# A change to a kernel

A Trainium2 kernel in raw Bass. Each change is traced through the code before it is run; then its result is given, and at the end why.

## The inputs

From the reference program:

~~~python
D_MODEL = 1024
BATCH = 1
SEQ = 512
DEPTH = 1
HEAD_DIM = 64
DIFF_HEADS = 4
DIFF_VDIM = 2 * HEAD_DIM
DIFF_WIDTH = DIFF_HEADS * DIFF_VDIM
DIL_HEADS = 4
DIL_WIDTH = DIL_HEADS * HEAD_DIM
DIL_WINDOWS = (128, 512, 2048)
DIL_DILATIONS = (1, 4, 16)
DIL_NKEYS = DIL_WINDOWS[0] // DIL_DILATIONS[0] + 1
MEM_HEADS = 4
MEM_WIDTH = MEM_HEADS * HEAD_DIM
N_MEM = 256
D_MIX = DIFF_WIDTH + DIL_WIDTH + MEM_WIDTH
C_DIFF_Q = 0
C_DIFF_K = C_DIFF_Q + DIFF_WIDTH
C_DIFF_V = C_DIFF_K + DIFF_WIDTH
C_DIL_Q = C_DIFF_V + DIFF_WIDTH
C_DIL_K = C_DIL_Q + DIL_WIDTH
C_DIL_V = C_DIL_K + DIL_WIDTH
C_MEM_Q = C_DIL_V + DIL_WIDTH
D_IN = C_MEM_Q + MEM_WIDTH
Q_BLOCK = 128
DIL_Q_BLOCK = 64
N_EXPERTS = 32
TOP_K = 4
D_FF = D_MODEL
SWIGLU_ALPHA = 1.702
SWIGLU_LIMIT = 7.0
MOE_BLOCK = 256
NORM_EPS = 1e-5
kernel_name = "hymba_diff_dilated_mem_moe_block"
_drawn_inputs = setup_inputs
def setup_inputs(seed: int = 0) -> dict:
    key = jax.random.key(seed)
    ks = jax.random.split(key, 18)
    f32 = jnp.float32
    def nrm(k, shape, scale):
        return jax.random.normal(k, shape, f32) * scale
    return {
        "x": nrm(ks[0], (BATCH, SEQ, D_MODEL), 1.0),
        "mem": nrm(ks[1], (BATCH, N_MEM, D_MODEL), 1.0),
        "attn_norm_g": 1.0 + nrm(ks[2], (DEPTH, D_MODEL), 0.02),
        "mem_norm_g": 1.0 + nrm(ks[3], (DEPTH, D_MODEL), 0.02),
        "w_in": nrm(ks[4], (DEPTH, D_MODEL, D_IN), D_MODEL ** -0.5),
        "diff_lambda_qk": nrm(ks[5], (DEPTH, 4, HEAD_DIM), 0.1),
        "diff_subln_g": 1.0 + nrm(ks[6], (DEPTH, DIFF_VDIM), 0.02),
        "w_mem_kv": nrm(ks[7], (DEPTH, D_MODEL, 2 * MEM_WIDTH), D_MODEL ** -0.5),
        "w_out": nrm(ks[8], (DEPTH, D_MIX, D_MODEL), D_MIX ** -0.5),
        "ffn_norm_g": 1.0 + nrm(ks[9], (DEPTH, D_MODEL), 0.02),
        "w_router": nrm(ks[10], (DEPTH, D_MODEL, N_EXPERTS), D_MODEL ** -0.5),
        "b_router": nrm(ks[11], (DEPTH, N_EXPERTS), 0.01),
        "w_gate_up": nrm(ks[12], (DEPTH, N_EXPERTS, D_MODEL, 2 * D_FF), D_MODEL ** -0.5),
        "b_gate_up": nrm(ks[13], (DEPTH, N_EXPERTS, 2 * D_FF), 0.01),
        "w_down": nrm(ks[14], (DEPTH, N_EXPERTS, D_FF, D_MODEL), D_FF ** -0.5),
        "b_down": nrm(ks[15], (DEPTH, N_EXPERTS, D_MODEL), 0.01),
        "final_norm_g": 1.0 + nrm(ks[16], (D_MODEL,), 0.02),
    }
def setup_inputs(seed=0):
    import zlib
    import numpy as np
    out = dict(_drawn_inputs(seed))
    spreads = {}
    factors = {'mem_norm_g': 6.366,
     'b_gate_up': 23.871,
     'b_down': 27.567,
     'final_norm_g': 8.171,
     'diff_lambda_qk': 3.029,
     'diff_subln_g': 6.07,
     'ffn_norm_g': 3.053,
     'b_router': 4.22}
    for name, (base, spread) in spreads.items():
        noise = np.random.default_rng([zlib.crc32(name.encode()), seed]).standard_normal(out[name].shape)
        drawn = base * np.exp(spread * noise) if base else spread * noise
        out[name] = __import__('jax').numpy.asarray(drawn.astype(out[name].dtype))
    for name, factor in factors.items():
        out[name] = (out[name] * factor).astype(out[name].dtype)
    return out
~~~

## The kernel

This version passes the check below. Parts that the changes do not touch are left out, as marked.

~~~python
import math
from contextlib import ExitStack
import numpy as np
import concourse.bass as bass
from concourse import mybir
F32 = mybir.dt.float32
F32R = mybir.dt.float32r
I32 = mybir.dt.int32
U32 = mybir.dt.uint32
ALU = mybir.AluOpType
ACT = mybir.ActivationFunctionType
AX_X = mybir.AxisListType.X
P = 128
D = 1024
KT = D // P
S = 512
NT = S // P
MEM = 256
DH = 64
HEADS = 4
DIL = ((128, 1), (512, 4), (2048, 16))
E = 32
TOPK = 4
FF = 1024
LIMIT = 7.0
ALPHA = 1.702
SIG_LIMIT = 1.0 / (1.0 + math.exp(-ALPHA * LIMIT))
EPS = 1e-5
LAM_INIT = 0.8 - 0.6 * math.exp(-0.3 * 0)
# ... lines 30 to 32 left out
HALF = KT // 2 * UC
PHASE_A_UNITS = 8
MAX_BLOCKS = 48
MAX_LOOPS = 46
NO_ROW = 2 * TOPK * S
C_IDENT, C_TRI, C_ONES, C_IOTA = 0, P, 2 * P, 3 * P
C_TOK = 4 * P
C_ROWMOD = C_TOK + NT
C_FIRST = C_ROWMOD + 1
N_CONST = C_FIRST + 2 * NT
# ... lines 43 to 73 left out
def hymba_layer(nc, x, mem, attn_norm_g, mem_norm_g, w_in, diff_lambda_qk, diff_subln_g, w_mem_kv,
# ... lines 75 to 79 left out
    h_dram = nc.dram_tensor("normed_rows", (S, D), F32).ap()
# ... lines 81 to 89 left out
    with ExitStack() as ctx:
        def sb(name, shape, dt):
            return ctx.enter_context(nc.sbuf_tensor(name, shape, dt))
        def sem(name):
            return ctx.enter_context(nc.semaphore(name))
        raw = sb("raw", [P, 6, HALF], F32)
        w_hi = sb("w_hi", [P, 4, HALF], F32R)
        w_lo = sb("w_lo", [P, 4, HALF], F32R)
        R = sb("turned", [P, 2 * KT * S], F32R)
        F = sb("arena", [P, 15360], F32)
        cst = sb("cst", [P, N_CONST], F32)
        gains = sb("gains", [P, 3 * KT + 1], F32)
        stat = sb("stat", [P, 8, 8], F32)
        nrm = sb("nrm", [P, 4, 16], F32)
        lamw = sb("lamw", [P, 8], F32)
        gu_psum = ctx.enter_context(nc.psum_tensor("gu_bank", [P, 4 * 512], F32))
        psum = [gu_psum[:, i * 512:(i + 1) * 512] for i in range(4)]
        turn_psum = ctx.enter_context(nc.psum_tensor("turn_bank", [P, 2 * 512], F32))
        psum += [turn_psum[:, i * 512:(i + 1) * 512] for i in range(2)]
        end_psum = ctx.enter_context(nc.psum_tensor("bank", [P, 2 * 512], F32))
# ... lines 110 to 113 left out
        rank_psum, count_psum = psum[4][:, 0:NT * E], psum[5][:, 0:E]
        first_psum, tab_psum = psum[6][:, 0:2], psum[5][:, 0:2 * MAX_BLOCKS]
        exp_psum = psum[5][:, 2 * MAX_BLOCKS:3 * MAX_BLOCKS]
        pair_turn = turn_psum[:, :].rearrange("p (j s) -> p j s", j=2)
        ident = cst[:, C_IDENT:C_IDENT + P]
        tri = cst[:, C_TRI:C_TRI + P]
        ones = cst[:, C_ONES:C_ONES + P]
        iota = cst[:, C_IOTA:C_IOTA + P]
        g_attn, g_mem, g_ffn = (gains[:, i * KT:(i + 1) * KT] for i in range(3))
# ... lines 123 to 128 stand in the diff
            if half == 15:
                return R[:, 0:HALF], R[:, KT * S:KT * S + HALF]
            slot = half - 11 if 12 <= half < 15 else half % 4
            return w_hi[:, slot, :], w_lo[:, slot, :]
        xr = F[:, 0:4096].rearrange("p (t d) -> p t d", t=NT)
        x1 = [F[:, d0:d0 + D] for d0 in (2 * D, 3 * D, 0, D)]
# ... lines 135 to 137 left out
        gain_rows = F[0:3 * KT + 1, 14592:14592 + P]
        qk = F[:, 0:7168].rearrange("p (i s) -> p i s", i=14)
        dil_v = F[:, 7168:8192].rearrange("p (t n) -> p t n", t=NT)
        mem_v = F[:, 8192:8704].rearrange("p (t n) -> p t n", t=2)
# ... lines 142 to 146 left out
        xn = F[:, 4096:8192].rearrange("p (t d) -> p t d", t=NT)
        hT = raw[:, 4, :].rearrange("p (i k s) -> p i k s", i=2, k=KT)
        g_row = F[:, 12288:13312]
# ... lines 150 to 167 left out
        chosen_sum = small(2 * E).rearrange("p (i e) -> p i e", i=2)
        first_key = small(NT)
        chosen = small(NT * E).rearrange("p (t e) -> p t e", t=NT)
# ... lines 171 to 183 left out
        first_hot = F[:, 8192:8704].rearrange("p (t s) -> p t s", t=NT)
# ... lines 185 to 188 left out
        end_turned, past_end = F[0:E, 15008:15009], F[0:E, 15016:15016 + MAX_BLOCKS]
# ... lines 190 to 196 left out
        idx_gather = F[:, 15000:15001].bitcast(I32)
# ... lines 198 to 203 left out
        h_row = F[:, 4096:5120]
# ... lines 205 to 212 left out
        hx, lx = (R[:, i * D:(i + 1) * D].rearrange("p (k s) -> p k s", k=KT) for i in (0, 1))
        ha, la = (R[:, i * D:(i + 1) * D].rearrange("p (k s) -> p k s", k=KT) for i in (2, 3))
        bias = R[:, 4 * D:5 * D]
        pick = R[:, 7 * D:7 * D + P]
        gains_turned, gains_ready = sem("gains_turned"), sem("gains_ready")
# ... lines 218 to 220 left out
        hi_ready, lo_ready, half_used = sem("hi_ready"), sem("lo_ready"), sem("half_used")
        dve_seq = sem("dve_seq")
        squares = sem("squares")
        normed = sem("normed")
        turn_in, turn_hi, turn_lo = sem("turn_in"), sem("turn_hi"), sem("turn_lo")
        proj_in, proj_out = sem("proj_in"), sem("proj_out")
        lam_dots, lam_exp, lam_ready = sem("lam_dots"), sem("lam_exp"), sem("lam_ready")
        sc_ready, max_done, exp_done, prob_ready = (
            sem(n) for n in ("sc_ready", "max_done", "exp_done", "prob_ready"))
        pt_in, pt_out, mix_lo, pv_done, out_done, rows_normed = (
            sem(n) for n in ("pt_in", "pt_out", "mix_lo", "pv_done", "out_done", "rows_normed"))
        x_again, wo_in, wo_done = [sem(f"x_again{i}") for i in range(2)], sem("wo_in"), sem("wo_done")
        rows_out = sem("rows_out")
# ... lines 234 to 241 stand in the diff
        bias_in_s, bias_ready = sem("bias_in_s"), sem("bias_ready")
        idx_ready, h_in, y_sent = (sem(n) for n in ("idx_ready", "h_in", "y_sent"))
        xtp_done, xhi_ready, xlo_ready = sem("xtp_done"), sem("xhi_ready"), sem("xlo_ready")
        atp_done, ahi_ready, alo_ready = sem("atp_done"), sem("ahi_ready"), sem("alo_ready")
        pick_ready = sem("pick_ready")
        map_ready, map_in, map_out, part_in, part_added = (
            sem(n) for n in ("map_ready", "map_in", "map_out", "part_in", "part_added"))
# ... lines 249 to 251 left out
        gf_in, fin_sum, fin_out, tail_go = sem("gf_in"), sem("fin_sum"), sem("fin_out"), sem("tail_go")
# ... lines 253 to 264 left out
        STEPS = len(tasks) + LAG_V
# ... lines 266 to 279 left out
        N_DENSE = 13
# ... lines 281 to 302 left out
        LAST_PV = STEPS - 3
# ... lines 304 to 334 left out
        GU, DN = KT, KT // 2
# ... lines 336 to 339 left out
        def _(sp):
            sp.dma_start(mr, mem_rows).then_inc(mem_in, 16)
            sp.dma_start(cst[:, :], const).then_inc(const_in, 16)
            for i, g in enumerate((attn_norm_g, mem_norm_g, ffn_norm_g)):
                sp.dma_start(gain_rows[i * KT:(i + 1) * KT, :], g.rearrange("o (k p) -> (o k) p", p=P)).then_inc(gains_in, 16)
            sp.dma_start(gain_rows[3 * KT:, :], diff_subln_g).then_inc(gains_in, 16)
            def first_phase(half):
                u, k0 = (half // 2, half % 2 * (KT // 2)) if half < 12 else out_halves[half - 12]
# ... lines 348 to 356 stand in the diff
                if half == 3:
                    sp.dma_start(pos, postab.rearrange("h p u -> p h u")).then_inc(pos_in, 16)
            sp.wait_ge(sc_ready, N_DIFF)
            sp.dma_start(F[:, 2 * D:4 * D].rearrange("p (t d) -> p t d", t=2), x_rows[:, 0:2, :]).then_inc(x_again[0], 16)
            sp.wait_ge(pt_in, turned[("mix", 0, NT - 1)] + 1)
            sp.dma_start(F[:, 0:2 * D].rearrange("p (t d) -> p t d", t=2), x_rows[:, 2:4, :]).then_inc(x_again[1], 16)
            def gate_up(e, k, i, free=None):
                if free is not None:
                    sp.wait_ge(lo_ready, free)
                sp.dma_start(raw[:, i % 6, :].rearrange("p (e n) -> p e n", e=1),
                             gu_dram[bass.ds(e, 1), :, k, :]
                             .rearrange("e p n -> p e n")).then_inc(raw_in[i % 6], 16)
# ... lines 369 to 373 left out
            for k in range(4):
                gate_up(0, k, k, 13 + k)
            sp.wait_ge(mix_lo, 2 * NT)
# ... lines 377 to 383 stand in the diff
            sp.wait_ge(lg_in, NT)
            gate_up(0, 4, 4)
            sp.wait_ge(exp_ready, 1)
            loops = sp.value_load(loops_i[0:1, :], min_val=E - 1, max_val=MAX_LOOPS)
# ... lines 388 to 420 left out
        def _(pool):
# ... lines 422 to 425 left out
            pool.wait_ge(max_done, real[("dil", 1, NT - 1)] + 1)
# ... lines 427 to 437 stand in the diff
                    pool.dma_start(bias_in[r0:r0 + E, :].rearrange("e (c n) -> e c n", c=2),
                                   b_gate_up[0].rearrange("e (c g n) -> g e c n", c=2, g=2)[g]).then_inc(bias_in_s, 16)
            pool.wait_ge(exp_ready, 1)
            loops = pool.value_load(loops_i[0:1, :], min_val=E - 1, max_val=MAX_LOOPS)
            def gather(column, n):
                n = n if isinstance(n, int) else pool.snap(n)
                pool.tensor_copy(idx_gather, tok_i[:, column]).then_inc(idx_ready, 1)
                pool.wait_ge(idx_ready, n)
                pool.sem_inc(gather_go, 1)
# ... lines 447 to 453 stand in the diff
                pool.dma_start(b_dn[t * E:(t + 1) * E, :], b_down[0]).then_inc(gf_in, 16)
            pool.tensor_copy(idx_scatter, y_row_i[:, bass.ds(loops, 1)]).then_inc(idx_ready, 1)
            pool.wait_ge(idx_ready, 2)
            pool.wait_ge(row_zero, 2)
            pool.indirect_dma_start(y_dram, bass.IndirectOffsetOnAxis(idx_scatter, 0), y_row, None,
                                    bounds_check=TOPK * S - 1, oob_is_err=False).then_inc(y_sent, 16)
            def scatter(b, n_idx):
                copied, rows, sent = pool.snap(n_idx), pool.snap(b + 2), pool.snap(b * 16 + 32)
# ... lines 462 to 466 left out
                pool.indirect_dma_start(y_dram, bass.IndirectOffsetOnAxis(idx_scatter, 0), y_row, None,
                                        bounds_check=TOPK * S - 1, oob_is_err=False).then_inc(y_sent, 16)
            with pool.Fori(1, loops) as b:
                pool.wait_ge(xtp_done, b + 1)
                gather(bass.ds(b + 1, 1), b * 2 + 1)
# ... lines 472 to 484 stand in the diff
            def hi_a(half):
                hi(half, split_home(half)[0], raw[:, half % 4, :], raw_in[half % 4], 16 * (half // 4 + 1))
            def turned_half(t, q, src):
                a.wait_ge(ht_in, 2 * t + q + 1)
                if t >= 2:
                    a.wait_ge(lg_in, t - 1)
                a.activation(hT[:, t % 2, 4 * q:4 * q + 4, :], src.rearrange("p (k s) -> p k s", k=4),
                             ACT.Copy).then_inc(ht_act, 1)
# ... lines 493 to 497 left out
            def hi_m(i, b=None):
                half, value = 16 + i, raw_value(i)
                hi(half if b is None else (b - 1) * 12 + half, w_hi[:, half % 4, :], raw[:, i % 6, :],
                   raw_in[i % 6], value if b is None else (b - 1) * 32 + value)
            def mean_square(src, col):
                a.activation(junk, src, ACT.Square, scale=1.0 / math.sqrt(D),
                             accum_out=nrm[:, 0, col:col + 1]).then_inc(squares, 1)
            a.wait_ge(mem_in, 16)
            for t in range(2):
                if t:
# ... lines 508 to 540 stand in the diff
            for n in range(4, N_DENSE):
                if n % 4 == 0:
                    hi_a(n // 2 + 2)
                    hi_a(n // 2 + 3)
                proj_evac(n, *dsts[n - 4])
            for i in range(STEPS):
# ... lines 547 to 591 left out
                if i in SPLIT_HI:
                    if SPLIT_HI[i] < 16:
                        hi_a(SPLIT_HI[i])
                    else:
                        hi_m(SPLIT_HI[i] - 16)
            square_rows(2, slice(0, D), 2, X1_DONE[2])
# ... lines 598 to 612 stand in the diff
                a.activation(into[:, 4 * q:4 * q + 4, :],
                             psum[6 + q][:, :].rearrange("p (k s) -> p k s", k=4), ACT.Copy).then_inc(ahi_ready, 1)
            def sigmoid(n):
                a.wait_ge(prod_ready, n)
                a.activation(sig_t, gu_psum[:, :].rearrange("p (i two) -> p two i", two=2)[:, 0, :], ACT.Sigmoid,
                             scale=ALPHA).then_inc(sig_ready, 1)
            def y_out(used, column, sent, bank=4):
                a.wait_ge(half_used, used)
                a.wait_ge(y_sent, sent)
                for c in range(2):
                    ins = a.activation(y_row[:, c * 512:(c + 1) * 512], psum[bank + c][:, :], ACT.Copy,
                                       scale=gate_t[:, column])
# ... lines 625 to 639 stand in the diff
                a.activation(y_row[:, c * 512:(c + 1) * 512], cst[:, 0:512], ACT.Copy, scale=0.0).then_inc(row_zero, 1)
            a.wait_ge(exp_ready, 1)
            loops = a.value_load(loops_i[0:1, :], min_val=E - 1, max_val=MAX_LOOPS)
# ... lines 643 to 681 left out
        def _(v):
            seq = [0]
            def link(ins):
                seq[0] += 1
                ins.then_inc(dve_seq, 1)
                v.wait_ge(dve_seq, seq[0])
# ... lines 688 to 701 left out
            def lo(half, home, raw_ap):
                v.wait_ge(hi_ready, half + 1)
                v.tensor_tensor(home[1], raw_ap, home[0].bitcast(F32), ALU.subtract).then_inc(lo_ready, 1)
            def lo_a(half):
                lo(half, split_home(half), raw[:, half % 4, :])
            def lo_m(i, b=None):
# ... lines 708 to 727 stand in the diff
                link(v.tensor_tensor_reduce(lam_in[:, 2 * j, :], lam_in[:, 2 * j, :], lam_in[:, 2 * j + 1, :],
                                            1.0, 0.0, ALU.mult, ALU.add, lamw[:, j:j + 1]))
            v.tensor_copy(lamw[:, 6:8], lamw[:, 0:2]).then_inc(lam_dots, 1)
            v.wait_ge(squares, 2 + NT)
# ... lines 732 to 748 stand in the diff
                r = real[t]
# ... lines 750 to 812 left out
            def turned_half(t, src):
                v.wait_ge(ht_in, 2 * t + 2)
                if t >= 2:
                    v.wait_ge(lg_in, t - 1)
                v.tensor_copy(hT[:, t % 2, 4:8, :], src.rearrange("p (k s) -> p k s", k=4)).then_inc(ht_dve, 1)
# ... lines 818 to 823 left out
            def choose_experts(t0, t1):
                n = t1 - t0
                link(v.tensor_copy(top_f[:, t0:t1, :], top_i[:, t0:t1, :]))
# ... lines 827 to 834 stand in the diff
                if (k, c) == (0, 0) and t % 2 == 0:
# ... lines 836 to 838 left out
                v.tensor_tensor(half_row, psum[BANK["out", j]], half_row, ALU.add).then_inc(wo_done, 1)
            for i in range(ALL_STEPS):
# ... lines 841 to 849 left out
                if i == LAST_PV + 2:
                    turned_half(2, psum[3])
                if i == LAST_PV + 3:
                    v.wait_ge(g_row_in, 16)
# ... lines 854 to 859 stand in the diff
                    combine(task(i - 1))
# ... lines 861 to 868 left out
                    finish(task(i - LAG_V))
# ... lines 870 to 883 stand in the diff
            route_top(3)
# ... lines 885 to 906 stand in the diff
            for j in (2, 3):
                link(v.scalar_tensor_tensor(out=n_blk, in0=count, scalar=float(P * j), in1=n_blk,
# ... lines 909 to 929 left out
            v.tensor_tensor(blk_hot[:, :, 1, :], blk_hot[:, :, 2, :],
                            gate_e.rearrange("p t k -> p (t k)").unsqueeze(2).to_broadcast([P, pairs, MAX_BLOCKS]),
# ... lines 932 to 938 stand in the diff
            def read_table():
                v.wait_ge(tab_in, 1)
                link(v.tensor_scalar(y_row_i, tab_psum[:, 0:MAX_BLOCKS], float(NO_ROW), None, ALU.add))
                link(v.tensor_copy(gate_t, tab_psum[:, MAX_BLOCKS:2 * MAX_BLOCKS]))
# ... lines 943 to 948 stand in the diff
                v.tensor_copy(loops_i, n_blk[:, 0:1]).then_inc(exp_ready, 1)
                v.wait_ge(exp_ready, 1)
            def split_biases():
                v.wait_ge(bias_in_s, 64)
                v.wait_ge(half_used, 16)
                up_bias = bias_in.rearrange("p (i two) -> p two i", two=2)[:, 1, :]
                link(v.tensor_scalar(up_bias, up_bias, 1.0, None, ALU.add))
                link(v.tensor_copy(bias, bias_in))
# ... lines 957 to 966 stand in the diff
                                high[:, 4 * q:4 * q + 4, :].bitcast(F32), ALU.subtract).then_inc(alo_ready, 1)
            def choose(into, ready, column):
                v.tensor_scalar(into, cst[:, C_ROWMOD:C_ROWMOD + 1].to_broadcast([P, P]), exp_f[:, column], None,
                                ALU.is_equal).then_inc(ready, 1)
            def clamp(n):
# ... lines 972 to 975 left out
                v.scalar_tensor_tensor(out=up_t, in0=pairs[:, 0, :], scalar=LIMIT, in1=up_t, op0=ALU.min,
                                       op1=ALU.mult).then_inc(prod_ready, 1)
            def activate(n, turns):
                v.wait_ge(sig_ready, n)
                if turns is not None:
# ... lines 981 to 1003 stand in the diff
            with v.Fori(1, loops) as b:
# ... lines 1005 to 1064 left out
        def _(pe):
            def three(bank, a, b, first=False, last=False):
                pe.matmul(bank, a[0], b[0], start=first, stop=False)
                pe.matmul(bank, a[0], b[1], start=False, stop=False)
                return pe.matmul(bank, a[1], b[0], start=False, stop=last)
            def w_part(slot, c0, c1):
                return w_hi[:, slot, c0:c1], w_lo[:, slot, c0:c1]
# ... lines 1072 to 1077 stand in the diff
                    if k % 4 == 0:
# ... lines 1079 to 1087 stand in the diff
                if part != 0:
                    ins.then_inc(half_used if is_last else proj_in, 1)
            def project_out(j):
                t, k, c = OUTS[j]
                half = 12 + 2 * k + c
# ... lines 1093 to 1100 left out
            def turn_x1(t, q, bank):
                pe.wait_ge(wo_done, X1_DONE[t] - 1 + q)
                for k in range(4):
                    c0 = (4 * q + k) * P
                    ins = pe.transpose(bank[:, k * P:(k + 1) * P], x1[t][:, c0:c0 + P], ident)
                ins.then_inc(ht_in, 1)
# ... lines 1107 to 1114 stand in the diff
                        ins = pe.matmul(bank, hT[:, t % 2, k, :], w_rt[:, k, :], start=k == 0, stop=k == KT - 1)
                ins.then_inc(lg_in, 1)
            def fill(kind, n, part):
# ... lines 1118 to 1124 left out
                    turn_x1(0, n, psum[BANK[kind, n]])
                else:
# ... lines 1127 to 1152 stand in the diff
                t = task(i)
                if is_real(t):
                    kind, h, qb = t
                    r = real[t]
                    if r == N_DIFF:
                        pe.wait_ge(proj_out, 20)
# ... lines 1159 to 1229 left out
            pe.wait_ge(out_done, NR)
            turn_x1(3, 0, psum[0])
# ... lines 1232 to 1272 stand in the diff
                pe.wait_ge(pick_ready, n_pick)
                for c in range(4):
                    rows = slice(c % 2 * 2 * E, (c % 2 + 1) * 2 * E)
# ... lines 1276 to 1278 left out
            def turn_rows(n_h):
                pe.wait_ge(h_in, n_h)
                for k in range(KT):
                    ins = pe.transpose(psum[6 + k // 4][:, k % 4 * P:(k % 4 + 1) * P],
                                       h_row[:, k * P:(k + 1) * P], ident)
                ins.then_inc(xtp_done, 1)
# ... lines 1285 to 1290 left out
            def down(j, i, b, rows=(ha, la), bank=4):
                slot = half_in(i, b)
                for kk in range(2):
                    k = 2 * j + kk
                    for c in range(2):
                        at0 = kk * D + c * 512
# ... lines 1297 to 1313 stand in the diff
                pe.wait_ge(sig_ready, b)
                pe.wait_ge(xlo_ready, b * 2 + 2)
                for k in range(GU):
                    gate_up(k, GU + k, b)
                    if k == 2:
# ... lines 1319 to 1325 stand in the diff
            b = loops
            pe.wait_ge(sig_ready, b)
            pe.wait_ge(xlo_ready, b * 2 + 2)
# ... lines 1329 to 1383 left out
~~~

## The check

Each version is built for the chip and then run in the instruction-level simulator with its race detector on. The run must end, and the outputs must be finite and agree with the reference within bounds. A version can fail by a data race, a semaphore race, a deadlock, NaN or inf, wrong values, a read of memory that it has not written, or a refusal by the build. The simulator fills memory that was never written with NaN and refuses most reads of bytes that still belong to an earlier tile.

## Change 1, to the kernel above

~~~diff
--- before.py
+++ after.py
@@ -123,6 +123,7 @@
         g_mix = gains[:, 3 * KT:3 * KT + 1]
         act_hi = R[:, 0:KT * S].rearrange("p (k s) -> p k s", k=KT)
         act_lo = R[:, KT * S:].rearrange("p (k s) -> p k s", k=KT)
+        mem_hi, mem_lo = (w[:, 3, :].rearrange("p (k s) -> p k s", k=KT) for w in (w_hi, w_lo))
         mix_hi = [w_hi[:, 0, :].rearrange("p (k s) -> p k s", k=4), act_hi[:, 4:8, :]]
         mix_low = [w_lo[:, 0, :].rearrange("p (k s) -> p k s", k=4), act_lo[:, 4:8, :]]
         def split_home(half):
@@ -234,8 +235,8 @@
         router_in, g_row_in = sem("router_in"), sem("g_row_in")
         ht_in, ht_act, ht_dve, lg_in, z_out = (sem(n) for n in ("ht_in", "ht_act", "ht_dve", "lg_in", "z_out"))
         w_rt_ready, top_ready, gates_e = sem("w_rt_ready"), sem("top_ready"), sem("gates_e")
-        first_ready, first_in, first_idx, exp_ready, past_ready = (
-            sem(n) for n in ("first_ready", "first_in", "first_idx", "exp_ready", "past_ready"))
+        first_ready, first_in, exp_in, exp_ready, past_ready = (
+            sem(n) for n in ("first_ready", "first_in", "exp_in", "exp_ready", "past_ready"))
         gather_go, scatter_go = sem("gather_go"), sem("scatter_go")
         chosen_ready, rank_in, hot_ready, tab_in, tab_ready = (
             sem(n) for n in ("chosen_ready", "rank_in", "hot_ready", "tab_in", "tab_ready"))
@@ -348,9 +349,8 @@
                 sp.dma_start(raw[:, half % 4, :].rearrange("p (k n) -> p k n", k=KT // 2),
                              phase_a[u][:, k0:k0 + KT // 2, :]).then_inc(raw_in[half % 4], 16)
             first_phase(0)
-            first_phase(1)
             sp.dma_start(xr, x_rows).then_inc(x_in, 16)
-            for half in range(2, 2 * PHASE_A_UNITS):
+            for half in range(1, 2 * PHASE_A_UNITS):
                 if half >= 4:
                     sp.wait_ge(lo_ready, half - 3)
                 first_phase(half)
@@ -377,7 +377,7 @@
             sp.wait_ge(pv_done, NR)
             gate_up(0, 5, 5)
             for t in (0, 2, 3):
-                sp.wait_ge(normed, 6 + t + 1)
+                sp.wait_ge(normed, 6 + t + 1 + t // 3)
                 sp.dma_start(h_dram[t * P:(t + 1) * P, :], xn[:, t, :]).then_inc(rows_out, 16)
             gate_up(0, 6, 6, 17)
             gate_up(0, 7, 7, 18)
@@ -427,11 +427,9 @@
             pool.dma_start(g_row, ffn_norm_g.to_broadcast([P, D])).then_inc(g_row_in, 16)
             pool.wait_ge(normed, 6 + 2)
             pool.dma_start(h_dram[P:2 * P, :], xn[:, 1, :]).then_inc(y_sent, 16)
-            pool.wait_ge(first_idx, 1)
             pool.wait_ge(rows_out, 16 * (NT - 1))
             pool.wait_ge(y_sent, 16)
-            pool.indirect_dma_start(h_row, None, h_dram, bass.IndirectOffsetOnAxis(idx_gather, 0),
-                                    bounds_check=S - 1, oob_is_err=False).then_inc(h_in, 16)
+            pool.wait_ge(xtp_done, 1)
             for g in range(2):
                 for i in range(2):
                     r0 = (2 * g + i) * E
@@ -447,7 +445,7 @@
                 pool.indirect_dma_start(h_row, None, h_dram,
                                         bass.IndirectOffsetOnAxis(idx_gather, 0),
                                         bounds_check=S - 1, oob_is_err=False).then_inc(h_in, 16)
-            pool.wait_ge(xtp_done, 1)
+            pool.wait_ge(tab_ready, 1)
             gather(slice(1, 2), 1)
             pool.dma_start(g_final, final_norm_g.unsqueeze(0).to_broadcast([P, D])).then_inc(gf_in, 16)
             for t in range(NT):
@@ -472,13 +470,15 @@
                 scatter(b - 1, b * 2 + 2)
             scatter(loops - 1, loops * 2 + 1)
             pool.wait_ge(y_sent, loops * 16 + 32)
-            pool.wait_ge(h_in, loops * 16 + 16)
+            pool.wait_ge(h_in, loops * 16)
         @block.scalar
         def _(a):
             def hi(half, home, raw_ap, raw_sem, value):
                 a.wait_ge(raw_sem, value)
                 if not isinstance(half, int):
                     a.wait_ge(half_used, half - 3)
+                elif half == 3:
+                    a.wait_ge(half_used, 2)
                 elif half >= 4:
                     a.wait_ge(half_used, HOME_FREE.get(half, half - 3))
                 a.activation(home, raw_ap, ACT.Copy).then_inc(hi_ready, 1)
@@ -508,33 +508,35 @@
                     a.wait_ge(squares, t)
                 mean_square(mr[:, t, :], t)
             hi_a(0)
-            hi_a(1)
             a.wait_ge(gains_ready, 1)
             for k in range(KT):
                 a.wait_ge(turn_in, k + 1)
-                a.activation(act_hi[:, k, 0:MEM], psum[k][:, 0:MEM], ACT.Copy,
+                a.activation(mem_hi[:, k, :], psum[k][:, 0:MEM], ACT.Copy,
                              scale=g_mem[:, k:k + 1]).then_inc(turn_hi, 1)
             a.wait_ge(x_in, 16)
             a.wait_ge(normed, 2)
             for t in range(NT):
                 a.wait_ge(squares, 2 + t)
                 mean_square(xr[:, t, :], t)
+            hi_a(1)
             a.wait_ge(lam_dots, 1)
             a.activation(lamw[:, 2:4], lamw[:, 0:2], ACT.Exp).then_inc(lam_exp, 1)
-            hi_a(2)
-            hi_a(3)
             def proj_evac(n, dst, width):
                 wait_tile(a, n)
                 a.activation(dst, psum[proj_bank(n)][:, 0:width], ACT.Copy).then_inc(proj_out, 1)
+            def turned_x(ks):
+                for k in ks:
+                    a.wait_ge(turn_in, KT + k + 1)
+                    a.activation(act_hi[:, k, :], psum[4 + k % 4][:, :], ACT.Copy,
+                                 scale=g_attn[:, k:k + 1]).then_inc(turn_hi, 1)
+            turned_x(range(4))
+            hi_a(2)
             for j in range(2):
                 proj_evac(j, mem_k[:, j, :], MEM)
-            for t in range(2):
-                proj_evac(2 + t, mem_v[:, t, :], MEM)
-            for k in range(KT):
-                a.wait_ge(turn_in, KT + k + 1)
-                a.activation(act_hi[:, k, :], psum[k][:, :], ACT.Copy,
-                             scale=g_attn[:, k:k + 1]).then_inc(turn_hi, 1)
-            n = 4
+            proj_evac(2, mem_v[:, 0, :], MEM)
+            turned_x(range(4, KT))
+            proj_evac(3, mem_v[:, 1, :], MEM)
+            hi_a(3)
             dsts = [(qk[:, i, :], S) for i in range(8)] + [(diff_v[:, t, :], 512) for t in range(NT)]
             dsts += [(qk[:, 8 + i, :], S) for i in range(4)]
             dsts += [(dil_v[:, t, :], 256) for t in range(NT)] + [(qk[:, 12 + i, :], S) for i in range(2)]
@@ -598,15 +600,16 @@
             square_rows(3, slice(0, 512), 3, X1_DONE[3] - 1)
             turned_half(3, 0, psum[0])
             square_rows(3, slice(512, D), 4, X1_DONE[3])
+            turned_half(3, 1, psum[1])
             hi_m(2)
             a.wait_ge(top_ready, 1)
             for t in range(NT):
                 a.activation(gate_e[:, t, :], top[:, t, 0:TOPK], ACT.Exp, bias=ntop[:, t:t + 1],
                              accum_out=gate_s[:, t:t + 1]).then_inc(gates_e, 1)
             hi_m(3)
-            def turn_x(q, n):
-                a.wait_ge(xtp_done, n)
-                a.activation(hx[:, 4 * q:4 * q + 4, :],
+            def turn_x(q, n, into=hx, turned_rows=xtp_done):
+                a.wait_ge(turned_rows, n)
+                a.activation(into[:, 4 * q:4 * q + 4, :],
                              psum[6 + q][:, :].rearrange("p (k s) -> p k s", k=4), ACT.Copy).then_inc(xhi_ready, 1)
             def turn_act(q, n, into=ha):
                 a.wait_ge(atp_done, n)
@@ -625,15 +628,16 @@
                 ins.then_inc(y_free, 1)
             a.sem_inc(y_free, 1)
             a.sem_inc(ahi_ready, 1)
-            turn_x(0, 1)
-            turn_x(1, 1)
+            turn_x(0, 1, ha, first_in)
+            turn_x(1, 1, ha)
             for i in range(4, GU):
                 hi_m(i)
-            for i in range(GU, GU + 3):
+            for i in range(GU, GU + 2):
                 hi_m(i)
-            sigmoid(1)
             turn_x(0, 2)
             turn_x(1, 2)
+            hi_m(GU + 2)
+            sigmoid(1)
             hi_m(GU + 3)
             a.wait_ge(bias_ready, 2)
             for c in range(2):
@@ -708,20 +712,19 @@
                 half = 16 + i
                 lo(half if b is None else (b - 1) * 12 + half, (w_hi[:, half % 4, :], w_lo[:, half % 4, :]),
                    raw[:, i % 6, :])
-            v.wait_ge(gains_turned, 1)
-            link(v.tensor_copy(gains[:, :], psum[0][:, 0:3 * KT + 1]))
-            v.tensor_scalar(g_mix, g_mix, 1.0 - LAM_INIT, None, ALU.mult).then_inc(gains_ready, 1)
-            v.wait_ge(gains_ready, 1)
             v.wait_ge(squares, 2)
             rsqrt(2)
             for t in range(2):
                 v.tensor_scalar(mr[:, t, :], mr[:, t, :], nrm[:, 1, t:t + 1], None, ALU.mult).then_inc(normed, 1)
+            v.wait_ge(gains_turned, 1)
+            link(v.tensor_copy(gains[:, :], psum[7][:, MEM:MEM + 3 * KT + 1]))
+            v.tensor_scalar(g_mix, g_mix, 1.0 - LAM_INIT, None, ALU.mult).then_inc(gains_ready, 1)
+            v.wait_ge(gains_ready, 1)
             lo_a(0)
-            lo_a(1)
             for k in range(KT):
                 v.wait_ge(turn_hi, k + 1)
-                v.scalar_tensor_tensor(out=act_lo[:, k, 0:MEM], in0=psum[k][:, 0:MEM], scalar=g_mem[:, k:k + 1],
-                                       in1=act_hi[:, k, 0:MEM].bitcast(F32), op0=ALU.mult,
+                v.scalar_tensor_tensor(out=mem_lo[:, k, :], in0=psum[k][:, 0:MEM], scalar=g_mem[:, k:k + 1],
+                                       in1=mem_hi[:, k, :].bitcast(F32), op0=ALU.mult,
                                        op1=ALU.subtract).then_inc(turn_lo, 1)
             v.wait_ge(lam_in_s, 16)
             for j in range(2):
@@ -732,17 +735,18 @@
             rsqrt(NT)
             for t in range(NT):
                 v.tensor_scalar(xr[:, t, :], xr[:, t, :], nrm[:, 1, t:t + 1], None, ALU.mult).then_inc(normed, 1)
-            lo_a(2)
-            lo_a(3)
+            lo_a(1)
             v.wait_ge(lam_exp, 1)
             link(v.tensor_tensor(lamw[:, 4:5], lamw[:, 3:4], lamw[:, 2:3], ALU.subtract))
             link(v.tensor_scalar(lamw[:, 5:6], lamw[:, 4:5], LAM_INIT, None, ALU.subtract))
             for k in range(KT):
+                if k == 4:
+                    lo_a(2)
                 v.wait_ge(turn_hi, KT + k + 1)
-                v.scalar_tensor_tensor(out=act_lo[:, k, :], in0=psum[k][:, :], scalar=g_attn[:, k:k + 1],
+                v.scalar_tensor_tensor(out=act_lo[:, k, :], in0=psum[4 + k % 4][:, :], scalar=g_attn[:, k:k + 1],
                                        in1=act_hi[:, k, :].bitcast(F32), op0=ALU.mult,
                                        op1=ALU.subtract).then_inc(turn_lo, 1)
-            for half in range(4, 10):
+            for half in range(3, 10):
                 lo_a(half)
             v.wait_ge(pos_in, 16)
             def soft(t):
@@ -827,8 +831,8 @@
                 link(v.tensor_tensor(picked[:, t0:t1], iota[:, 0:E].unsqueeze(1).unsqueeze(1).to_broadcast([P, n, TOPK, E]),
                                      top_f[:, t0:t1, 0:TOPK].unsqueeze(3).to_broadcast([P, n, TOPK, E]), ALU.is_equal))
                 return v.tensor_reduce(chosen[:, t0:t1, :], picked[:, t0:t1].rearrange("p t k e -> p t e k"), AX_X, ALU.add)
-            def norm_rows(t):
-                v.scalar_tensor_tensor(out=xn[:, t, :], in0=x1[t], scalar=nrm[:, 1, t:t + 1], in1=g_row,
+            def norm_rows(t, cols=slice(0, D)):
+                v.scalar_tensor_tensor(out=xn[:, t, cols], in0=x1[t][:, cols], scalar=nrm[:, 1, t:t + 1], in1=g_row[:, cols],
                                        op0=ALU.mult, op1=ALU.mult).then_inc(normed, 1)
             def add_residual(j):
                 t, k, c = OUTS[j]
@@ -854,6 +858,8 @@
                     v.wait_ge(squares, 6 + 3)
                     rsqrt(3)
                     norm_rows(0)
+                if i == LAST_PV + 4:
+                    norm_rows(1)
                 if is_real(task(i)):
                     soft(task(i))
                 if is_real(task(i - 1)):
@@ -870,14 +876,12 @@
                 if i == 34:
                     v.wait_ge(router_in, 32)
                     v.tensor_tensor(w_rt, w_rt, g_ffn.unsqueeze(2).to_broadcast([P, KT, E]), ALU.mult).then_inc(w_rt_ready, 1)
-            norm_rows(1)
             v.wait_ge(z_out, 1)
             for t in range(3):
                 route_top(t)
             link(choose_experts(0, 3))
             link(v.tensor_tensor(chosen_sum[:, 0, :], chosen[:, 0, :], chosen[:, 1, :], ALU.add))
             v.tensor_tensor(chosen_sum[:, 1, :], chosen_sum[:, 0, :], chosen[:, 2, :], ALU.add).then_inc(chosen_ready, 1)
-            turned_half(3, psum[1])
             v.wait_ge(squares, 6 + 5)
             link(v.tensor_tensor(nrm[:, 0, 3:4], nrm[:, 0, 3:4], nrm[:, 0, 4:5], ALU.add))
             rsqrt(1, 3)
@@ -885,22 +889,21 @@
             choose_experts(3, 4).then_inc(chosen_ready, 1)
             v.wait_ge(chosen_ready, 2)
             v.tensor_scalar(ntop, top[:, :, 0], -1.0, None, ALU.mult).then_inc(top_ready, 1)
-            for t in (2, 3):
-                norm_rows(t)
+            norm_rows(2)
+            norm_rows(3, slice(0, 512))
             v.wait_ge(rank_in, 1)
             link(v.scalar_tensor_tensor(out=first_key, in0=chosen[:, :, 0], scalar=float(NO_ROW),
                                         in1=rank_psum.rearrange("p (t e) -> p t e", t=NT)[:, :, 0], op0=ALU.mult, op1=ALU.add))
             v.scalar_tensor_tensor(out=first_hot, in0=iota.unsqueeze(1).to_broadcast([P, NT, P]), scalar=float(NO_ROW),
                                    in1=first_key.unsqueeze(2).to_broadcast([P, NT, P]), op0=ALU.add,
                                    op1=ALU.is_equal).then_inc(first_ready, 1)
+            norm_rows(3, slice(512, D))
             link(v.tensor_tensor(lower, top_f[:, :, 0:TOPK].unsqueeze(2).to_broadcast([P, NT, TOPK, TOPK]),
                                  top_f[:, :, 0:TOPK].unsqueeze(3).to_broadcast([P, NT, TOPK, TOPK]), ALU.is_lt))
             link(v.tensor_reduce(y_at, lower.rearrange("p t k j -> p (t k) j"), AX_X, ALU.add))
             y_at_k = y_at.rearrange("p (t k) -> p t k", k=TOPK)
             link(v.tensor_tensor(y_at_k, y_at_k, cst[:, C_TOK:C_TOK + NT].unsqueeze(2).to_broadcast([P, NT, TOPK]),
                                  ALU.add))
-            v.wait_ge(first_in, 1)
-            v.tensor_scalar(idx_gather, first_psum[:, 0:1], float(NO_ROW), None, ALU.add).then_inc(first_idx, 1)
             v.wait_ge(rank_in, 2)
             count = count_psum
             link(v.tensor_scalar(n_blk, count, float(P), 1.0, ALU.is_gt, ALU.add))
@@ -932,7 +935,7 @@
                             ALU.mult)
             v.tensor_tensor(blk_hot[:, :, 0, :], blk_hot[:, :, 2, :],
                             y_at.unsqueeze(2).to_broadcast([P, pairs, MAX_BLOCKS]), ALU.mult)
-            for i in range(4):
+            def lane_compare(i):
                 v.tensor_tensor(lane_four[i], iota.unsqueeze(1).to_broadcast([P, 4, P]),
                                 loc_f[:, 4 * i:4 * i + 4].unsqueeze(2).to_broadcast([P, 4, P]),
                                 ALU.is_equal).then_inc(hot_ready, 1)
@@ -943,6 +946,7 @@
                 v.tensor_scalar(tok_i, y_row_i, 2, None, ALU.arith_shift_right).then_inc(tab_ready, 1)
                 v.wait_ge(tab_ready, 1)
             def number_blocks():
+                v.wait_ge(exp_in, 1)
                 link(v.tensor_scalar(exp_f, exp_psum, float(E - 1), None, ALU.min))
                 link(v.tensor_copy(exp_i, exp_f))
                 link(v.tensor_scalar(n_blk[:, 0:1], b_end[:, E - 1:E], 1.0, None, ALU.subtract))
@@ -957,10 +961,10 @@
                 for r0 in (E, 3 * E):
                     v.tensor_tensor(bias[r0:r0 + E, :], bias_in[r0:r0 + E, :], bias[r0:r0 + E, :].bitcast(F32),
                                     ALU.subtract).then_inc(bias_ready, 1)
-            def turn_x(q, n):
+            def turn_x(q, n, high=hx, low=lx):
                 v.wait_ge(xhi_ready, n)
-                v.tensor_tensor(lx[:, 4 * q:4 * q + 4, :], psum[6 + q][:, :].rearrange("p (k s) -> p k s", k=4),
-                                hx[:, 4 * q:4 * q + 4, :].bitcast(F32), ALU.subtract).then_inc(xlo_ready, 1)
+                v.tensor_tensor(low[:, 4 * q:4 * q + 4, :], psum[6 + q][:, :].rearrange("p (k s) -> p k s", k=4),
+                                high[:, 4 * q:4 * q + 4, :].bitcast(F32), ALU.subtract).then_inc(xlo_ready, 1)
             def turn_act(q, n, high=ha, low=la):
                 v.wait_ge(ahi_ready, n)
                 v.tensor_tensor(low[:, 4 * q:4 * q + 4, :], psum[6 + q][:, :].rearrange("p (k s) -> p k s", k=4),
@@ -981,23 +985,27 @@
                     v.wait_ge(atp_done, turns)
                 v.scalar_tensor_tensor(out=act, in0=sig_t, scalar=SIG_LIMIT, in1=up_t, op0=ALU.min,
                                        op1=ALU.mult).then_inc(act_ready, 1)
-            turn_x(0, 1)
-            turn_x(1, 2)
+            turn_x(0, 1, ha, la)
+            number_blocks()
+            for i in (1, 2, 3):
+                lane_compare(i)
+            v.wait_ge(xtp_done, 1)
+            lane_compare(0)
+            turn_x(1, 2, ha, la)
             lo_m(2)
             lo_m(3)
+            choose(pick, pick_ready, slice(0, 1))
             read_table()
-            number_blocks()
-            choose(pick, pick_ready, slice(0, 1))
             for i in range(4, GU):
                 lo_m(i)
             split_biases()
             for i in range(GU, GU + 2):
                 lo_m(i)
+            turn_x(0, 3)
+            turn_x(1, 4)
             clamp(1)
             choose(pick, pick_ready, slice(1, 2))
             lo_m(GU + 2)
-            turn_x(0, 3)
-            turn_x(1, 4)
             activate(1, None)
             lo_m(GU + 3)
             loops = v.value_load(loops_i[0:1, :], min_val=E - 1, max_val=MAX_LOOPS)
@@ -1072,6 +1080,7 @@
             def project(n, part=None):
                 u, width, turned_out, c0, s0, is_last = TILES[n]
                 bank = psum[proj_bank(n)][:, 0:width]
+                rows_hi, rows_lo = (mem_hi, mem_lo) if u == 0 else (act_hi, act_lo)
                 for k in range(KT) if part is None else range(part * (KT // 2), (part + 1) * (KT // 2)):
                     half = 2 * u + k // 4
                     at0 = k % 4 * UC + c0
@@ -1079,9 +1088,9 @@
                         pe.wait_ge(lo_ready, half + 1)
                     if turned_out:
                         ins = three(bank, w_part(half % 4, at0, at0 + P),
-                                    (act_hi[:, k, s0:s0 + width], act_lo[:, k, s0:s0 + width]), k == 0, k == KT - 1)
+                                    (rows_hi[:, k, s0:s0 + width], rows_lo[:, k, s0:s0 + width]), k == 0, k == KT - 1)
                     else:
-                        ins = three(bank, (act_hi[:, k, s0:s0 + P], act_lo[:, k, s0:s0 + P]),
+                        ins = three(bank, (rows_hi[:, k, s0:s0 + P], rows_lo[:, k, s0:s0 + P]),
                                     w_part(half % 4, at0, at0 + width), k == 0, k == KT - 1)
                     if is_last and k == 3:
                         ins.then_inc(half_used, 1)
@@ -1107,8 +1116,8 @@
             def route(t, bank):
                 pe.wait_ge(w_rt_ready, 1)
                 for q in range(2):
-                    if t == 0 or q == 0:
-                        pe.wait_ge(ht_act, q + 1 if t == 0 else t + 2)
+                    if t in (0, 3) or q == 0:
+                        pe.wait_ge(ht_act, q + 1 if t == 0 else t + 2 + q)
                     else:
                         pe.wait_ge(ht_dve, t)
                     for k in range(4 * q, 4 * q + 4):
@@ -1127,26 +1136,40 @@
                     route(0, psum[BANK[kind, n]][:, 0:E])
             pe.wait_ge(const_in, 16)
             pe.wait_ge(gains_in, 64)
-            pe.transpose(psum[0][:, 0:3 * KT + 1], gain_rows, ident[0:3 * KT + 1, 0:3 * KT + 1]).then_inc(gains_turned, 1)
-            pe.wait_ge(gains_ready, 1)
+            pe.transpose(psum[7][:, MEM:MEM + 3 * KT + 1], gain_rows, ident[0:3 * KT + 1, 0:3 * KT + 1]).then_inc(gains_turned, 1)
             pe.wait_ge(normed, 2)
             for k in range(KT):
+                if k == KT - 1:
+                    pe.wait_ge(gains_ready, 1)
                 for t in range(2):
                     ins = pe.transpose(psum[k][:, t * P:(t + 1) * P], mr[:, t, k * P:(k + 1) * P], ident)
                 ins.then_inc(turn_in, 1)
             pe.wait_ge(turn_lo, KT)
             for n in range(4):
-                project(n)
-            pe.wait_ge(normed, 6)
-            pe.wait_ge(proj_out, 4)
-            for k in range(KT):
-                for t in range(NT):
-                    ins = pe.transpose(psum[k][:, t * P:(t + 1) * P], xr[:, t, k * P:(k + 1) * P], ident)
-                ins.then_inc(turn_in, 1)
-            pe.wait_ge(turn_lo, 2 * KT)
-            for n in range(4, N_DENSE):
-                if n >= 8:
-                    pe.wait_ge(proj_out, n - 3)
+                project(n, 0)
+            def turn_rows_of_x(q):
+                pe.wait_ge(normed, 6)
+                for k in range(4 * q, 4 * q + 4):
+                    if q:
+                        pe.wait_ge(turn_lo, KT + k - 3)
+                    for t in range(NT):
+                        ins = pe.transpose(psum[4 + k % 4][:, t * P:(t + 1) * P], xr[:, t, k * P:(k + 1) * P], ident)
+                    ins.then_inc(turn_in, 1)
+            turn_rows_of_x(0)
+            for n in range(3):
+                project(n, 1)
+            turn_rows_of_x(1)
+            project(3, 1)
+            for part in range(2):
+                for n in range(4, 8):
+                    if part == 0:
+                        pe.wait_ge(proj_out, n - 3)
+                        pe.wait_ge(turn_lo, KT + 4)
+                    else:
+                        pe.wait_ge(turn_lo, 2 * KT)
+                    project(n, part)
+            for n in range(8, N_DENSE):
+                pe.wait_ge(proj_out, n - 3)
                 project(n)
             pe.wait_ge(proj_out, N_DENSE)
             for i in range(ALL_STEPS):
@@ -1232,41 +1255,45 @@
             route(2, z_psum[2])
             turn_x1(3, 1, psum[1])
             route(3, z_psum[3])
-            def rank(t):
-                bank = rank_psum[:, t * E:(t + 1) * E]
-                if t:
-                    pe.matmul(bank, ones, chosen[:, 0, :] if t == 1 else chosen_sum[:, t - 2, :], start=True, stop=False)
-                return pe.matmul(bank, tri, chosen[:, t, :], start=t == 0, stop=True)
+            ranks = [rank_psum[:, t * E:(t + 1) * E] for t in range(NT)]
             pe.wait_ge(mix_lo, 2 * NT)
             pe.wait_ge(chosen_ready, 1)
-            for t in range(NT - 1):
-                rank(t)
+            for t in range(NT):
+                if t:
+                    pe.matmul(ranks[t], ones, chosen[:, 0, :] if t == 1 else chosen_sum[:, t - 2, :], start=True, stop=False)
+                if t < NT - 1:
+                    pe.matmul(ranks[t], tri, chosen[:, t, :], start=t == 0, stop=True)
+            pe.matmul(count_psum, ones, chosen_sum[:, 1, :], start=True, stop=False)
             pe.wait_ge(chosen_ready, 2)
-            rank(NT - 1).then_inc(rank_in, 1)
-            pe.matmul(count_psum, ones, chosen_sum[:, 1, :], start=True, stop=False)
+            pe.matmul(ranks[3], tri, chosen[:, 3, :], start=False, stop=True).then_inc(rank_in, 1)
             pe.matmul(count_psum, ones, chosen[:, 3, :], start=False, stop=True).then_inc(rank_in, 1)
             pe.wait_ge(first_ready, 1)
-            for t in range(NT):
-                ins = pe.matmul(first_psum, first_hot[:, t, :], cst[:, C_FIRST + 2 * t:C_FIRST + 2 * t + 2],
-                                start=t == 0, stop=t == NT - 1)
-            ins.then_inc(first_in, 1)
+            for q in range(2):
+                pe.wait_ge(normed, 6 + NT + q)
+                for k in range(4):
+                    for t in range(NT):
+                        ins = pe.matmul(psum[6 + q][:, k * P:(k + 1) * P], xn[:, t, (4 * q + k) * P:(4 * q + k + 1) * P],
+                                        first_hot[:, t, :], start=t == 0, stop=t == NT - 1)
+                ins.then_inc(xtp_done if q else first_in, 1)
+                if q == 0:
+                    pe.wait_ge(past_ready, 1)
+                    pe.matmul(exp_psum, ones[0:E, :], past_end, start=True, stop=True).then_inc(exp_in, 1)
             def fill_table():
-                pe.wait_ge(past_ready, 1)
-                pe.matmul(exp_psum, ones[0:E, :], past_end, start=True, stop=True)
-                for i in range(NT * TOPK):
-                    if i % 4 == 0:
-                        pe.wait_ge(hot_ready, i // 4 + 1)
+                for n in range(NT * TOPK):
+                    i = (n + 4) % (NT * TOPK)
+                    if n % 4 == 0:
+                        pe.wait_ge(hot_ready, n // 4 + 1)
                     ins = pe.matmul(tab_psum, lane_hot[i], blk_hot[:, i, 0:2, :].rearrange("p j b -> p (j b)"),
-                                    start=i == 0, stop=i == NT * TOPK - 1)
+                                    start=n == 0, stop=n == NT * TOPK - 1)
                 ins.then_inc(tab_in, 1)
             def half_in(i, b):
                 half = 16 + i
                 pe.wait_ge(lo_ready, half + 1 if b is None else (b - 1) * 12 + (half + 1))
                 return half % 4
-            def gate_up(k, i, b):
+            def gate_up(k, i, b, rows=(hx, lx)):
                 slot = half_in(i, b)
                 for c in range(4):
-                    ins = three(psum[c], (hx[:, k, :], lx[:, k, :]), w_part(slot, c * 512, (c + 1) * 512),
+                    ins = three(psum[c], (rows[0][:, k, :], rows[1][:, k, :]), w_part(slot, c * 512, (c + 1) * 512),
                                 first=k == 0)
                 ins.then_inc(half_used, 1)
             def gu_bias(n_pick):
@@ -1297,17 +1324,17 @@
                         ins = three(psum[bank + c], (rows[0][:, k, :], rows[1][:, k, :]),
                                     w_part(slot, at0, at0 + 512), first=k == 0, last=k == KT - 1)
                 ins.then_inc(half_used, 1)
-            turn_rows(16)
             pe.wait_ge(xlo_ready, 1)
             for k in range(GU):
                 if k == 4:
                     pe.wait_ge(xlo_ready, 2)
-                gate_up(k, k, None)
+                gate_up(k, k, None, (ha, la))
                 if k == 1:
                     fill_table()
+                if k == GU - 2:
+                    turn_rows(16)
             pe.wait_ge(bias_ready, 2)
             gu_bias(1)
-            turn_rows(32)
             pe.wait_ge(exp_ready, 1)
             loops = pe.value_load(loops_i[0:1, :], min_val=E - 1, max_val=MAX_LOOPS)
             with pe.Fori(1, loops) as b:
@@ -1319,7 +1346,7 @@
                         turn_acts(b)
                 gu_bias(b + 1)
                 pe.wait_ge(alo_ready, b * 2)
-                turn_rows(b * 16 + 32)
+                turn_rows(b * 16 + 16)
                 pe.wait_ge(y_free, b)
                 for j in range(DN):
                     down(j, 2 * GU + j, b)
~~~

### Trace

**Step 1. Hunks in order.**
- Aliases: `mem_hi, mem_lo` view slot 3 of `w_hi`/`w_lo`; semaphore `first_idx` becomes `exp_in`.
- SP: `first_phase(1)` after `x`; store waits on `normed` become 7, 9, 11.
- Pool: the first indirect gather goes; `xtp_done` and `tab_ready` waits; final `h_in` is `loops * 16`.
- ACT: `hi` waits `half_used` 2 for half 3; memory rows go to `mem_hi`; x rows come from `psum[4 + k % 4]`; `turned_half(3, 1)`; `turn_x` into `ha`.
- DVE: gains read from `psum[7]`; `norm_rows` gets columns and moves; `number_blocks`, `lane_compare` and `turn_x` reordered.
- PE: `project` in parts; x turned in two groups; ranks interleaved; block 0 formed by matmuls from `xn`; table order rotated; `turn_rows(16)` moved.

**Step 2. Gains in `psum[7]`.** PE writes columns 256:281 and DVE reads them. Can the memory transposes hit bank 7 meanwhile? k = 0..6 use banks 0..6, and `if k == KT - 1: pe.wait_ge(gains_ready, 1)` holds k = 7. DVE raises `normed` to 2 before it waits on `gains_turned`, and PE issues the gains transpose before waiting on `normed`; no cycle.

**Step 3. Slot 3 shared with half 3.** The view needs 8 × 256 = 2048 columns, the size of a [4, 512] half. Who may overwrite it? `hi_a(3)` waits `half_used` 2. If tile 3 is unit 0's last tile (`TILES` is left out; `proj_in` counts are unchanged), `project(3, 0)` gives 1 and `project(3, 1)` gives 2, after all memory-row reads. `lo_a(3)` follows `hi_ready` 4. Halves 0, 1, 2 use slots 0, 1, 2. Half 1 loads after x, and half 5 waits `lo_ready` 2; that holds.

**Step 4. x turns against projections.** `turn_rows_of_x(0)` writes banks 4..7 after `turn_lo` 8, so memory evacuation is over. k = 4 waits `turn_lo` 9, k = 7 waits 12: each bank has been read by ACT and then DVE. The old `n >= 8` wait on `proj_out` n-3 implies a four-deep rotation, and the new waits for n = 4..7 ask `proj_out` 1..4. `proj_bank` is left out; banks 0..3 fit, but no printed line proves it.

**Step 5. Is there a cycle here?** ACT: x squares, `hi_a(1)`, turns 0..3, `hi_a(2)`, tiles 0..2, turns 4..7, tile 3, `hi_a(3)`. PE: parts 0 of tiles 0..3, turns 0..3, parts 1 of tiles 0..2, turns 4..7, part 1 of tile 3. DVE gives `lo_ready` 2 after `normed` 6, before the turns. PE turns 4..7 need `turn_lo` up to 12, which DVE gives before `lo_a(2)`. Tile 4 part 0 needs `lo_ready` 3, met at k = 4. Tile 7 needs `proj_out` 4, after ACT's turns 4..7, already supplied. Part 1 needs `lo_ready` 4 and `turn_lo` 16. Everything progresses. The `qk` evacuation over `xr` starts after tile 4's `proj_in`, and matmuls complete in order, so the transposes have read `xr`.

**Step 6. Routing.** ACT adds `ht_act` 6 for row 3's second half. `route(3)` waits 5 and then 6; rows 1 and 2 keep 3 and 4 with `ht_dve` 1 and 2. ACT waits `ht_in` 8 and `lg_in` 2. The removed DVE wait is not needed: row 3 still depends on `squares` 11.

**Step 7. `normed`.** Row 0 gives 7, row 1 gives 8, row 2 gives 9, row 3's halves 10 and 11. Pool's 8 and SP's 7, 9, 11 match. Row 1 now runs at `LAST_PV + 4`, after `rsqrt(3)`. `ALL_STEPS` is left out, so that this step occurs is not visible.

**Step 8. Ranks.** `ranks[3]` opens with `start=True` after ranks 0..2 closed in bank 4; count opens in bank 5. Then each closes with `start=False`, with no start between in its own bank. The bits survive. Count now writes bank 5 after `chosen_ready` 1, not 2; could `route_top(3)` still be reading `z_psum[3]` there? The definition is left out, so this stays open.

**Step 9. Block 0.** The product of `xn` [tokens, d] and `first_hot` [tokens, slots] is [d, slots], the layout the row transpose gave. Unfilled slots become zero, which is finite. Groups in banks 6 and 7 close one by one, so each `start` leaves older data intact. q = 0 waits `normed` 10, q = 1 waits 11. `first_hot` at 8192:8704 does not touch `xn` at 4096:8192. All operands are F32 in SBUF.

**Step 10. `h_row` is the same memory as `xn[:, 0, :]`.** Can the gather overwrite it early? Pool waits `rows_out` 48, `y_sent` 16 and `xtp_done` 1, which follows both product groups. The new `tab_ready` wait covers `tok_i`. Padding rows retain finite old `xn`. The bias loads also follow `xtp_done`.

**Step 11. Bank 5: count, `exp_psum`, table.** The exp matmul waits `past_ready`, after DVE's count reads. DVE reads it in `number_blocks` after `exp_in`. Could the table's first matmul collide with that read? It waits `hot_ready` 1, now raised by `lane_compare(1)` after `number_blocks`. n = 0, 4, 8, 12 use lanes 4, 8, 12, 0, matching comparisons 1, 2, 3, 0. `lane_compare(0)` waits `xtp_done`.

**Step 12. `ha`, `la`.** R[2048:4096] was also `mix_hi[1]`; ACT writes after `first_in`, behind every `project_out` on PE. `turn_rows(16)` rewrites banks 6 and 7 after PE passed `xlo_ready` 2. The next write of `ha` follows `atp_done`, behind `gate_up(7)`.

**Step 13. Counts to the loop.** `xtp_done`: 1 from q = 1, 2 from `turn_rows(16)`. `xhi_ready` and `xlo_ready` reach 4; b = 1 asks `xlo_ready` 4. `h_in`: 16 before the loop, 32 in b = 1, `loops * 16` in the last trip, as Pool's end wait says. ACT's `hi_m(8)`, `hi_m(9)`, `hi_m(10)` need `half_used` 21, 22, 23, all supplied by `gate_up` up to k = 6. `turn_rows(16)` needs Pool, which needs DVE's `read_table`, placed before `lo_m(4)`. `clamp(1)` follows `gate_up(7)`, and `sigmoid(1)` follows it. No cycle.

**Step 14. Weighing.** No printed line yields a fault. The riskiest new access is the gather into `h_row` over `xn`, closed by `pool.wait_ge(xtp_done, 1)` with the `rows_out` wait. What remains is unseen: `proj_bank`, `z_psum`, `ALL_STEPS`, `junk`. A bank conflict would be the likeliest failure; the forecast is a pass.

Verdict before the run: it passes the check (chance of passing: 82 in 100).

### Result

The version passed the check. It also gave the right result on a Trainium2 chip.

## Why change 1 passed

A near version failed with a data race:

~~~text
RaceCondition: Single-core race (core 0)
WRITE(arena) without proper synchronization with prior op READ(arena) which is PE instruction #1316, but this WRITE is only synchronized with PE instructions through #1291. The current op is SDMA packets on SWDGE queue 0 (qPoolDynamic) engines 0,1,2,3,4,5,6,7,8,9,10,11,12,13,14,15 (#10 on engine 0).
Prior Instruction I-4126 :  PE Matmult wait:S[hot_ready]>=1 out=[dt.float32@turn_bank_set+512:[[1024, 128], [1, 96]]] in=[dt.float32@arena_set+11840:[[15360, 128], [1, 96]], dt.float32@arena_set+8704:[[15360, 128], [1, 128]]] start_tensor_calc=True stop_tensor_calc=False tile_size=(128, 128) tile_position=(0, 0) 
[cut]
~~~

From that version to this one:

~~~diff
--- before.py
+++ after.py
@@ -446,4 +446,5 @@
                                         bass.IndirectOffsetOnAxis(idx_gather, 0),
                                         bounds_check=S - 1, oob_is_err=False).then_inc(h_in, 16)
+            pool.wait_ge(tab_ready, 1)
             gather(slice(1, 2), 1)
             pool.dma_start(g_final, final_norm_g.unsqueeze(0).to_broadcast([P, D])).then_inc(gf_in, 16)
~~~

The most fragile place is the Pool queue before `gather(slice(1, 2), 1)`. In the kernel before the change, DVE ran `read_table()` and then `number_blocks()`, so `pool.wait_ge(exp_ready, 1)` also meant that PE had finished the table and DVE had read it. The change moves `number_blocks()` ahead of every `lane_compare`, so `exp_ready` now says nothing about the table. `xtp_done` says nothing either: it now comes from the last block-0 matmul with `xn`, ahead of `fill_table()`.

The near version shows the gap. Its SWDGE write to the arena was ordered only through PE #1291. From there two `gate_up` calls of 12 matmuls each lead to #1316, the first table matmul (`hot_ready` >= 1), which reads the arena at 11840 and 8704. #1291 is thus the matmul that raises `xtp_done`. The message does not name the writing line. It is likely the `g_final` or a `b_dn` load, whose homes are not printed; the gather's `h_row` at 4096:5120 does not meet those reads.

`pool.wait_ge(tab_ready, 1)` follows `tab_in`, raised by the last table matmul, so it puts these loads, and the read of `tok_i`, after the table. The deciding rule comes from code and message: a wait orders only what its increment follows.

The trace in hindsight. The forecast was right. Step 10 came closest: "The new `tab_ready` wait covers `tok_i`" is true. It left out that the same line keeps the later Pool loads off the table matmuls' operands, and that `exp_ready` had carried this order before `number_blocks()` moved. Steps 3, 4, 7 and 8 rested on left-out `TILES`, `proj_bank`, `ALL_STEPS` and `z_psum`; the pass settles those doubts for the simulator, and the chip run gave the right result.

To carry over. When a producer is moved earlier on its engine, list every wait on its semaphore and what else that wait used to imply; each later DMA that reuses memory another engine reads needs a wait whose increment follows the last reader of those bytes.
